# A change to a kernel

A Trainium2 kernel in Tile. Each change is traced through the code before it is run; then its result is given, and at the end why.

## The reference

~~~python
import numpy as np
def setup_inputs():
    batch, n_heads, seq_t, seq_s, channels = 8, 12, 512, 512, 64
    return {
        "x": np.random.randn(batch, n_heads, seq_t, channels).astype(np.float32),
        "y": np.random.randn(batch, n_heads, seq_s, channels).astype(np.float32),
    }
def reference(x: np.ndarray, y: np.ndarray) -> np.ndarray:
    return np.einsum('bhtc,bhsc->bhts', x, y).astype(np.float32)
import numpy as _np_drawn
_drawn = setup_inputs
def setup_inputs():
    _np_drawn.random.seed(105514959)
    return _drawn()
~~~

## The kernel

This version passes the check below.

~~~python
from contextlib import ExitStack
import concourse.bass as bass
import concourse.tile as tile
from concourse import bass_utils, mybir
from concourse._compat import with_exitstack
@with_exitstack
def kernel_body(
    ctx: ExitStack,
    tc: tile.TileContext,
    x: bass.AP,
    y: bass.AP,
    out: bass.AP,
):
    nc = tc.nc
    B, H, T, C = x.shape
    _, _, S, _ = y.shape
    P = 128
    G = 16
    Q = P // G
    R = T // Q
    NG = B * H // G
    NH = 2 * NG
    V = G // 4
    K = 8
    E = R // K
    D = 32
    SLOTS = 5
    TURNS = NH // 2
    SPLIT = V * NH - 2 * V + 1
    GROUP = 4
    MANY = 2
    BANKS = MANY * K + 2
    BEHIND = {SPLIT: range(3), SPLIT + 4: range(3, 5)}
    APART = ((32, 4, 0), (33, 4, 8), (52, 11, 16), (53, 11, 38))
    REST = 60
    TURN = 4 * V
    fp32 = mybir.dt.float32
    bf16 = mybir.dt.bfloat16
    u32 = mybir.dt.uint32
    COPY = mybir.ActivationFunctionType.Copy
    assert C == 2 * D and S == T and R == 2 * D and Q * V == D
    xv = x.rearrange("b h t c -> (b h t c)").rearrange("(g p n) -> g p n", p=P, n=R * C)
    yv = y.rearrange("b h t c -> (b h t c)").rearrange("(g p n) -> g p n", p=P, n=R * C)
    ov = out.rearrange("b h t s -> (b h t s)").rearrange(
        "(o u h q n) -> o h q u n", u=2, h=V, q=Q * E, n=K * S
    )
    sb = ctx.enter_context(tc.tile_pool(name="sb", bufs=1))
    ps = ctx.enter_context(tc.tile_pool(name="ps", bufs=1, space=bass.MemoryType.PSUM))
    slots = [sb.tile([P, K * S], fp32, name=f"slot{i}") for i in range(SLOTS)]
    keep = sb.tile([P, (NG - 1) * R * D + (2 * NG - 1) * R // 2 * D], u32, name="keep")
    xks = [
        keep[:, i * R * D:(i + 1) * R * D].bitcast(bf16).rearrange("p (r c) -> p r c", c=C)
        for i in range(NG - 1)
    ]
    y_places = [
        keep[:, (2 * (NG - 1) + i) * R // 2 * D:(2 * (NG - 1) + i + 1) * R // 2 * D]
        for i in range(2 * NG - 1)
    ]
    ybs = [y_places[:NG - 1], y_places[NG - 1:]]
    spare = sb.tile([P, 2, D], fp32, name="spare")
    xbs = [sb.tile([P, K * E * D], u32, name=f"xb{half}") for half in range(2)]
    xTs = [sb.tile([P, K * D * E], u32, name=f"xT{i}") for i in range(2)]
    yTs = [sb.tile([P, D * R // 2], u32, name=f"yT{i}") for i in range(2)]
    pms = [ps.tile([P, 4, S], fp32, name=f"pm{i}") for i in range(2)]
    engines = {"act": nc.scalar, "dve": nc.vector, "pool": nc.gpsimd, "pe": nc.tensor, "sp": nc.sync}
    sems, ticks, known, snaps, writer, readers = {}, {}, {e: {} for e in engines}, {}, {}, {}
    def need(name, points, known_by=None, held=None):
        best = {}
        for p, v in points:
            if known[name].get(p, 0) < v:
                best[p] = max(best.get(p, 0), v)
        for p, v in list(best.items()):
            if any(snaps[q, w].get(p, 0) >= v for q, w in best.items() if q != p):
                del best[p]
        if known_by is not None:
            assert all(p in dict(known_by) and v <= dict(known_by)[p] for p, v in best.items())
        for p, v in best.items():
            if held is not None:
                held.append((p, v))
            elif known_by is None:
                engines[name].wait_ge(sems[p], v)
            known[name][p] = v
            for q, w in snaps[p, v].items():
                known[name][q] = max(known[name].get(q, 0), w)
    lanes = {"act": ("act", *(f"ev{i}" for i in range(TURN))), "dve": ("dve", "tr0", "tr1")}
    def emit(name, make, reads=(), writes=(), dma=None, lane=None, known_by=None, held=None):
        points = [writer[r] for r in (*reads, *writes) if r in writer]
        points += [v for w in writes for v in readers.get(w, ())]
        if name == "pool" and name in ticks:
            points.append((name, ticks[name]))
        need(name, points, known_by, held)
        p, step = (lane or name, 1) if dma is None else (f"dma{dma}", 16)
        if p not in sems:
            sems[p] = tc.alloc_semaphore(p)
        if held is not None:
            held.append(make)
        elif make is not None:
            make().then_inc(sems[p], step)
        at = (p, ticks.get(p, 0) + step)
        ticks[p] = at[1]
        snaps[at] = {**known[name], p: at[1]}
        if dma is None:
            for q in lanes.get(name, (name,)):
                snaps[at][q] = ticks.get(q, 0)
        for r in reads:
            readers.setdefault(r, []).append(at)
        for w in writes:
            writer[w], readers[w] = at, []
    made_slots, loaded, held = [], {}, {}
    in_front = ["dve", "pool", "dve", "act"]
    def copy(name, dst, src, reads, writes):
        emit(
            name,
            lambda: nc.scalar.activation(dst, src, COPY)
            if name == "act"
            else engines[name].tensor_copy(dst, src),
            reads,
            writes,
        )
    def both(i):
        return [("slot", i, 0), ("slot", i, 1)]
    def slot():
        made_slots.append(len(made_slots) % SLOTS)
        return made_slots[-1]
    def load(n):
        i = loaded[n] = slot()
        emit(
            "sp",
            lambda: nc.sync.dma_start(slots[i], (yv if n % 2 else xv)[n // 2]),
            writes=both(i),
            dma=i,
        )
    def compress(n):
        i = loaded.pop(n)
        g = n // 2
        if n % 2 == 0:
            xk = g % (NG - 1)
            dst = xks[xk].rearrange("p r c -> p (r c)")
            copy("act", dst, slots[i], both(i), [("xk", xk)])
            return
        ys = slots[i].rearrange("p (r c) -> p r c", c=C)
        for half in range(2):
            b = g % (NG - 1 + half)
            yv2 = ybs[half][b].bitcast(bf16).rearrange("p (j c w) -> p j w c", j=R // 2, w=2)
            for ch in range(2):
                copy(
                    in_front[2 * half + ch],
                    yv2[ch * 64:(ch + 1) * 64],
                    ys[half * 64:(half + 1) * 64, :, ch * D:(ch + 1) * D].rearrange(
                        "p (j w) c -> p j w c", w=2
                    ),
                    both(i),
                    [("yb", half, b, ch)],
                )
    def mix(i, name, part):
        g, half = divmod(i, 2)
        ch, u = divmod(part, 2)
        lo = half * 64 + u * D
        xk = g % (NG - 1)
        xv2 = xbs[half].bitcast(bf16).rearrange("p (k e c u) -> p k e c u", k=K, e=E, u=2)
        copy(
            name,
            xv2[part * D:(part + 1) * D, :, :, :, u],
            xks[xk][lo:lo + D, :, ch * D:(ch + 1) * D].rearrange("p (e k) c -> p k e c", k=K),
            [("xk", xk)],
            [("xb", half, part)],
        )
    def transposes(i):
        g, half = divmod(i, 2)
        b = g % (NG - 1 + half)
        emit(
            "dve",
            lambda: nc.vector.transpose(
                xTs[half].rearrange("p (k r e) -> p k e r", k=K, e=E),
                xbs[half].rearrange("p (k e c) -> p k e c", k=K, e=E),
            ),
            [("xb", half, part) for part in range(4)],
            [("xT", half)],
        )
        emit(
            "dve",
            lambda: nc.vector.transpose(
                yTs[half].rearrange("p (r j) -> p j r", r=D),
                ybs[half][b].rearrange("p (j c) -> p j c", c=D),
            ),
            [("yb", half, b, ch) for ch in range(2)],
            [("yT", half)],
            lane=f"tr{half}",
        )
    def products(o, k):
        half, pm = o // V % 2, k // 4
        turn, at = divmod(2 * o + pm, TURN)
        emit("pe", None, [("xT", half), ("yT", half)], [("pm", pm)],
             known_by=[(f"ev{(at - 2) % TURN}", turn + 1), (f"tr{half}", turn + 1)])
    def four(j, pm):
        half, h = divmod(j, V)
        xT = xTs[half].bitcast(bf16).rearrange("p (k h m) -> p k h m", k=K, h=V)
        yT = yTs[half].bitcast(bf16)
        for b in range(4):
            last = nc.tensor.matmul(
                pms[pm][:, b, :], xT[:, 4 * pm + b, h, :], yT[:, h * S:(h + 1) * S],
                start=True, stop=True,
            )
        return last
    def all_products():
        with nc.tensor.Fori(1, TURNS + 1, 1) as t:
            for j in range(2 * V):
                if j % V == 0:
                    nc.tensor.wait_ge(sems[f"tr{j // V}"], t)
                for pm in range(2):
                    nc.tensor.wait_ge(sems[f"ev{(2 * j + pm - 2) % TURN}"], t)
                    four(j, pm).then_inc(sems["pe"], 1)
                for o in BEHIND:
                    if o % (2 * V) == j:
                        with nc.tensor.If(t == o // (2 * V) + 1):
                            for step in held[o]:
                                if callable(step):
                                    step().then_inc(sems["pe"], 1)
                                else:
                                    nc.tensor.wait_ge(sems[step[0]], step[1])
    kept = keep[:, :BANKS * S].bitcast(fp32)
    runs = kept[:, :MANY * K * S].rearrange("p (j n) -> p j n", j=MANY)
    picked = keep[:, 3 * NG * R // 2 * D:].bitcast(bf16)[:, :BANKS * 96].rearrange("p (b m) -> p b m", b=BANKS)
    def pick():
        half, h = divmod(SPLIT % (2 * V), V)
        xT = xTs[half].bitcast(bf16).rearrange("p (k h q u) -> p k h q u", k=K, h=V, u=2)[:, :, h, :, 0]
        under = [("yb", 1, b, ch) for b in range(NG - 3, NG - 1) for ch in range(2)]
        for at, (p, many, first) in enumerate(APART):
            emit(
                "dve",
                lambda: nc.vector.tensor_copy(
                    picked[:, :MANY * K, p:p + 4 * many - 3:4].rearrange("p (j k) e -> p j k e", j=MANY),
                    xT[:, :, first:first + MANY * many].rearrange("p k (j e) -> p j k e", j=MANY),
                ),
                [("xT", half)],
                [("picked", at)] + (under if at == 0 else []),
            )
        emit(
            "dve",
            lambda: nc.vector.tensor_copy(
                picked[:, MANY * K:, 32::4].rearrange("p b (r c) -> p b r c", c=4),
                xT[:, :, REST:].rearrange("p (c b) r -> p b r c", b=2),
            ),
            [("xT", half)],
            [("picked", len(APART))],
        )
    def pieces(o):
        half, h = divmod(SPLIT % (2 * V), V)
        yT = yTs[half].bitcast(bf16)
        held[o] = []
        for g in BEHIND[o]:
            pm = (g - BEHIND[o][0]) % 2
            banks = range(g * GROUP, min(BANKS, (g + 1) * GROUP))
            def make(banks=banks, pm=pm):
                for b, bank in enumerate(banks):
                    last = nc.tensor.matmul(
                        pms[pm][:96, b, :], picked[:, bank, :], yT[:, h * S:(h + 1) * S],
                        start=True, stop=True,
                    )
                return last
            emit(
                "pe", make, [("picked", at) for at in range(len(APART) + 1)] + [("yT", half)],
                [("pm", pm)], held=held[o],
            )
            copy(
                "act" if pm else "dve", kept[:96, banks[0] * S:(banks[-1] + 1) * S],
                pms[pm].rearrange("p j s -> p (j s)")[:96, :len(banks) * S],
                [("pm", pm)], [("xk", g)],
            )
        need("pe", [v for pm in range(2) for v in readers[("pm", pm)]], held=held[o])
    def step():
        emit(
            "pool",
            lambda: nc.gpsimd.dma_start(
                spare[0:17:4, :, :D // 2], xv[0, 0:5].rearrange("p (a b c) -> p a b c", a=2, c=D)[:, :, 0, :D // 2]
            ),
            writes=["spare"],
            dma="step",
        )
    def send():
        dst = ov[SPLIT // V, SPLIT % V][:, 0]
        for p, many, first in APART:
            name = "sp" if many == 4 else "pool"
            if first == APART[-1][2]:
                step()
            emit(
                name,
                lambda: engines[name].dma_start(
                    dst[first:first + MANY * many].rearrange("(j e) n -> e j n", j=MANY),
                    runs[p:p + 4 * many - 3:4],
                ),
                reads=[("xk", g) for g in range(NG - 1)],
                dma="corner" if name == "sp" else "side",
            )
        emit(
            "sp",
            lambda: nc.sync.dma_start(
                dst[REST:].rearrange("r (c n) -> (r c) n", c=4), kept[32:93:4, MANY * K * S:]
            ),
            reads=[("xk", g) for g in range(NG - 1)],
            dma="corner",
        )
    def store(o, s):
        i, h = divmod(o, V)
        to, src = ov[i, h], slots[s]
        if o == SPLIT:
            to, src = to[:, 1], src[1::2]
        emit("sp", lambda: nc.sync.dma_start(to, src), reads=both(s), dma=s)
    def result(o, s):
        for k in range(0, K, 4):
            pm = k // 4
            products(o, k)
            emit(
                "act",
                lambda: nc.scalar.activation(
                    slots[s][:, k * S:(k + 4) * S], pms[pm].rearrange("p j s -> p (j s)"), COPY
                ),
                [("pm", pm)],
                [("slot", s, pm)],
                lane=f"ev{(2 * o + pm) % TURN}",
            )
        store(o, s)
    def prepare(i):
        if i < NH:
            transposes(i)
        if i + 1 < NH:
            for part in range(4):
                mix(i + 1, "dve", part)
    with tc.tile_critical():
        for at in (TURN - 2, TURN - 1):
            sems[f"ev{at}"] = tc.alloc_semaphore(f"ev{at}")
            ticks[f"ev{at}"] = 1
            nc.scalar.sem_inc(sems[f"ev{at}"], 1)
        for g in range(SLOTS):
            load(g)
        step()
        for half, name in enumerate(("dve", "pool")):
            emit(
                name,
                lambda: engines[name].memset(xbs[half], 0.0),
                writes=[("xb", half, part) for part in range(4)],
            )
        front = []
        for n in range(2 * NG):
            if n == 11:
                result(3, slot())
            compress(n)
            mix(n // 4, "pool", n % 4)
            if n == 4:
                transposes(0)
            if n < 5:
                load(n + SLOTS)
            elif n in (6, 8):
                load(n // 2 + 7)
            elif n < 10:
                front.append(slot())
            if n > 7 and n < 11:
                result(n - 8, front[n - 8])
            if n == 9:
                transposes(1)
        prepare(2)
        for o in range(V, V * NH):
            result(o, slot())
            if o in BEHIND:
                pieces(o)
            if o == max(BEHIND):
                send()
            if o % V == V - 1:
                prepare(o // V + 2)
            if o == SPLIT - V - 1:
                pick()
        all_products()
        need("pool", [(p, ticks[p]) for p in ("dmaside", "dmastep")])
        need("dve", [("dmacorner", ticks["dmacorner"])])
        for i, name in enumerate(("dve", "dve", "dve", "dve", "act")):
            need(name, [(f"dma{i}", ticks[f"dma{i}"])])
_INS = ['x', 'y']
_OUTS = [((8, 12, 512, 512), 'float32')]
def kernel(**inputs):
    import numpy as _np
    import concourse.bacc as _bacc
    import concourse.tile as _tile
    from concourse import mybir as _mybir
    from concourse.bass_utils import run_bass_kernel_spmd as _run
    nc = _bacc.Bacc("TRN2", target_bir_lowering=False, num_devices=1)
    arrays, args = {}, []
    for name in _INS:
        a = _np.ascontiguousarray(inputs[name])
        if a.dtype.kind in "iu":
            a = a.astype(_np.int64)
        arrays[f"in_{name}_dram"] = a
        args.append(nc.dram_tensor(f"in_{name}_dram", a.shape, _mybir.dt.from_np(a.dtype), kind="ExternalInput").ap())
    for i, (shape, dtype) in enumerate(_OUTS):
        dt = _mybir.dt.from_np(_np.dtype(dtype))
        args.append(nc.dram_tensor(f"out_{i}_dram", shape, dt, kind="ExternalOutput").ap())
    with _tile.TileContext(nc) as tc:
        kernel_body(tc, *args)
    r = _run(nc, [arrays], core_ids=[0])
    got = tuple(r.results[0][f"out_{i}_dram"] for i in range(len(_OUTS)))
    return got[0]
~~~

## The check

Each version is built for the chip and then run in the instruction-level simulator with its race detector on. The run must end, and the outputs must be finite and agree with the reference within bounds. A version can fail by a data race, a semaphore race, a deadlock, NaN or inf, wrong values, a read of memory that it has not written, or a refusal by the build. The simulator fills memory that was never written with NaN and refuses most reads of bytes that still belong to an earlier tile. Tile gives a tile its slot at its first write; tiles of one tag take their slots in the order in which the code first writes them, while other ready work may be reordered; a deadlock over slots is found when the kernel is built.

## Change 1, to the kernel above

~~~diff
--- before.py
+++ after.py
@@ -46,7 +46,10 @@
     )
     sb = ctx.enter_context(tc.tile_pool(name="sb", bufs=1))
     ps = ctx.enter_context(tc.tile_pool(name="ps", bufs=1, space=bass.MemoryType.PSUM))
-    slots = [sb.tile([P, K * S], fp32, name=f"slot{i}") for i in range(SLOTS)]
+    place = -(-nc.sbuf_base // 64) * 64
+    slots = [nc.alloc_sbuf_tensor("slot0", [P, K * S], fp32, align_bytes=64).ap()]
+    early = nc.alloc_sbuf_tensor_at("early", [P, K * S], fp32, offset=place, align_bytes=64).ap()
+    slots += [sb.tile([P, K * S], fp32, name=f"slot{i}") for i in range(1, SLOTS)]
     keep = sb.tile([P, (NG - 1) * R * D + (2 * NG - 1) * R // 2 * D], u32, name="keep")
     xks = [
         keep[:, i * R * D:(i + 1) * R * D].bitcast(bf16).rearrange("p (r c) -> p r c", c=C)
@@ -95,7 +98,9 @@
         if held is not None:
             held.append(make)
         elif make is not None:
-            make().then_inc(sems[p], step)
+            made = make().then_inc(sems[p], step)
+            if not ticks:
+                tc.no_tile_sem_insts.add(made.ins.name)
         at = (p, ticks.get(p, 0) + step)
         ticks[p] = at[1]
         snaps[at] = {**known[name], p: at[1]}
@@ -124,9 +129,10 @@
         return made_slots[-1]
     def load(n):
         i = loaded[n] = slot()
+        to = slots[i] if n else early
         emit(
             "sp",
-            lambda: nc.sync.dma_start(slots[i], (yv if n % 2 else xv)[n // 2]),
+            lambda: nc.sync.dma_start(to, (yv if n % 2 else xv)[n // 2]),
             writes=both(i),
             dma=i,
         )
@@ -326,12 +332,13 @@
         if i + 1 < NH:
             for part in range(4):
                 mix(i + 1, "dve", part)
+    load(0)
     with tc.tile_critical():
         for at in (TURN - 2, TURN - 1):
             sems[f"ev{at}"] = tc.alloc_semaphore(f"ev{at}")
             ticks[f"ev{at}"] = 1
             nc.scalar.sem_inc(sems[f"ev{at}"], 1)
-        for g in range(SLOTS):
+        for g in range(1, SLOTS):
             load(g)
         step()
         for half, name in enumerate(("dve", "pool")):
~~~

### Trace

1. The hunks, in order.
   - Hunk 1: `place` is `nc.sbuf_base` rounded up to 64. `slots[0]` becomes a raw SBUF tensor of [128, 4096] fp32, and `early` is a second raw tensor at offset `place`. Slots 1 to 4 stay in pool `sb`.
   - Hunk 2: `emit` keeps the result of `then_inc`. While `ticks` is empty it adds the instruction's name to `tc.no_tile_sem_insts`.
   - Hunk 3: `load(0)` writes `early`; every other load writes `slots[i]`.
   - Hunk 4: `load(0)` moves in front of `tc.tile_critical()`, and the loop inside runs over g = 1..4. Semaphore `dma0` is now allocated outside the critical section.

2. Constants: B·H = 96, G = 16, NG = 6, NH = 12, V = 4, Q = 8, R = 64, K = 8, E = 8, D = 32, S = 512. A slot is 8·512·4 = 16384 bytes per partition. An x load brings R·C = 64·64 = 4096 fp32 elements, also 16384 bytes, so the shape of `early` matches `xv[0]`.

3. Are `early` and `slots[0]` the same bytes? `place` is computed before either allocation. `alloc_sbuf_tensor("slot0", ..., align_bytes=64)` allocates next, with the same 64-byte alignment, and no other allocation stands between. An allocator that advances from `nc.sbuf_base` puts slot0 at exactly `place`. `alloc_sbuf_tensor_at(... offset=place ...)` names the same address and size. The allocator's body is not printed, but the printed lines agree with each other: `compress(0)`, reading `slots[0]`, finds the bytes that `early` received.

4. Could pool `sb` lie over slot0? The pool is entered before `place` is read. Tile gives its slots when scheduling, on leaving the TileContext, and a tile gets its slot only at first write. The raw allocation happens while the body is traced, before that. The point where Tile reads the SBUF base is not printed, so a residual risk stays here; nothing printed shows an overlap.

5. Space. Before: slots 5·16384 = 81920; `keep` = (5·64·32 + 11·32·32)·4 = (10240 + 11264)·4 = 86016; `spare` 256; `xbs` 2·8192 = 16384; `xTs` 16384; `yTs` 2·4096 = 8192. The sum is 209152. The Trainium skill's SBUF page leaves about 208 KiB, so about 3,700 bytes are free. Moving a slot out of the pool adds none beyond rounding of at most 63 bytes, and `early` is an alias that needs no new space. This closes.

6. Does `load(0)` run properly outside the critical section? `slot()` returns 0 and `loaded[0] = 0`. In `emit("sp", ...)`, `writer` and `readers` are empty, so `points` is empty and `need` emits no wait. `sems["dma0"]` is allocated, the DMA is made, and `then_inc(sems["dma0"], 16)` attaches. The skill's DMA page says the full 16 means that all data landed. `ticks` is still empty at the test, since `ticks[p] = at[1]` stands after it. So exactly this one instruction is exempted from Tile's own semaphore, which avoids two completion increments on one DMA. The names `made_slots`, `loaded`, `load` and `both` are all defined above the call.

7. Does a later `emit` hit `if not ticks` again? After `load(0)`, `ticks["dma0"] = 16`, so no. Held steps and `products` with `make` None skip the branch. `made` is used only where it is set.

8. Is the lambda's `to` bound properly? `make()` is called inside the same `emit`, so `to` has its value from that call. For n = 5, `slot()` gives 0 again and `to = slots[0]`, not `early`; both name the same bytes.

9. Who waits for the early DMA? `compress(0)` calls `copy("act", dst, slots[0], both(0), [("xk", 0)])`. `writer[("slot", 0, 0)]` is `("dma0", 16)`, and `known["act"]` lacks it, so `nc.scalar.wait_ge(dma0, 16)` is emitted before the activation. This read-after-write does not lean on Tile's tracking, which sees `early` and slot0 as different tensors.

10. The write-after-read on slot 0: in trip n = 0, `load(5)` follows `compress(0)`. Its points are the writer `("dma0", 16)` and the act reader; the reader's snapshot holds dma0 at 16, so only the act wait remains. The second DMA takes `dma0` from 16 to 32 after the first has fully landed. No two DMAs on `dma0` are in flight together, so the skill's warning about a shared semaphore is met.

11. Middle and last trips: results pass through slot 0 as stores on `dma0`, each waiting on the act copies and each rewrite waiting on the store. At the end `need("dve", [("dma0", ticks["dma0"])])` waits for the last total, which includes the first 16. The count is unchanged by moving the load.

12. Can Tile put the exempted load behind the critical section on SP? Then act would wait for `dma0 >= 16`, and SP would stand at `load(5)`'s wait on act: a hang. The load is traced first, has no predecessor, and is ready at once. The scheduler's heap goes by priority, and nothing ahead of the load competes on SP. The printed order keeps it first.

13. Could the remaining critical section touch slot0's bytes before the load lands? Slots 1 to 4 are separate, `step()` writes `spare`, and the memsets write `xbs`. The first slot0 access is the act read of step 9. The ordering of `ev14` and `ev15`, each incremented once by `nc.scalar.sem_inc`, is untouched, since `load` does not use the ev lanes.

14. Operand legality: `slots[0]` is now an AP from `.ap()`. Its uses are `.rearrange("p (r c) -> p r c")`, column slices and whole-AP operands; all are ordinary AP operations on a tensor of 128 partitions. The address is 64-byte aligned, so fp32 alignment holds. DMA from SP to SBUF with equal dtypes is legal.

15. Weighing: no fault follows from the printed lines. The riskiest new access is act's first read of `slots[0]`, written under the name `early`; the `dma0 >= 16` wait and the shared `place` close it. What stays open is unprinted allocator behaviour over the alias and the pool's base. The forecast is that the version passes.

Verdict before the run: it passes the check (chance of passing: 77 in 100).

### Result

The version read memory that it had not written, or went out of bounds.

~~~text
RuntimeError: Attempt to read data for sbuf tensor slot0 (id: 6) accessed memory that's potentially conflicting with
  - early_61 (line 51, id: 7)
~~~

## Why change 1 failed

Another version passed the same check. Against the failing version (the hunks that bear on the fault; 3 others are left out):

~~~diff
--- before.py
+++ after.py
@@ -46,10 +46,7 @@
     )
     sb = ctx.enter_context(tc.tile_pool(name="sb", bufs=1))
     ps = ctx.enter_context(tc.tile_pool(name="ps", bufs=1, space=bass.MemoryType.PSUM))
-    place = -(-nc.sbuf_base // 64) * 64
-    slots = [nc.alloc_sbuf_tensor("slot0", [P, K * S], fp32, align_bytes=64).ap()]
-    early = nc.alloc_sbuf_tensor_at("early", [P, K * S], fp32, offset=place, align_bytes=64).ap()
-    slots += [sb.tile([P, K * S], fp32, name=f"slot{i}") for i in range(1, SLOTS)]
+    slots = [sb.tile([P, K * S], fp32, name=f"slot{i}") for i in range(SLOTS)]
     keep = sb.tile([P, (NG - 1) * R * D + (2 * NG - 1) * R // 2 * D], u32, name="keep")
     xks = [
         keep[:, i * R * D:(i + 1) * R * D].bitcast(bf16).rearrange("p (r c) -> p r c", c=C)
@@ -129,10 +124,9 @@
         return made_slots[-1]
     def load(n):
         i = loaded[n] = slot()
-        to = slots[i] if n else early
         emit(
             "sp",
-            lambda: nc.sync.dma_start(to, (yv if n % 2 else xv)[n // 2]),
+            lambda: nc.sync.dma_start(slots[i], (yv if n % 2 else xv)[n // 2]),
             writes=both(i),
             dma=i,
         )
~~~

The rule comes from the check and the message: most reads are refused when their bytes still belong to another tensor. By the printed arithmetic, change 1 gives one range of 16384 bytes per partition two names, `nc.alloc_sbuf_tensor("slot0", ...)` and `nc.alloc_sbuf_tensor_at("early", ..., offset=place, ...)`. `to = slots[i] if n else early` sends the first transfer in under `early`. `compress(0)` then issues `copy("act", dst, slots[i], both(i), [("xk", xk)])`, reading under `slot0` before `load(5)` writes that name.

The message gives reader `slot0` and conflicting `early_61`, but no instruction; this activation is likely the one, being the first read of slot 0. The wait on `dma0` orders the two accesses in time but does not change whose bytes they are.

The repair's hunk 1 drops both raw tensors and makes slot 0 a pool tile again; the second hunk printed loads every n into `slots[i]`. Write and read then share a name, which removes the cause rather than hiding it.

On a chip, likely only the checker objects: the printed arithmetic aims both names at one address, and the skill's DMA page says the data has landed once the full 16 arrives. The message shows a conflict but not equal addresses, and no chip run shows the result: not run.

The trace in hindsight. Step 3 went wrong: "`compress(0)`, reading `slots[0]`, finds the bytes that `early` received." It tested only whether the addresses agree, and assumed that equal bytes make a legal read. The check as printed refuses "most reads of bytes that still belong to an earlier tile". With `to = slots[i] if n else early` writing and `slots[i]` in `compress` reading, the mismatch of names was visible before the run.

Step 9 came within a line of it, noting that Tile "sees `early` and slot0 as different tensors", yet used this only for ordering. Step 15 repeats the error by closing the read with the wait and the shared `place`. Step 12 also overreached: a load that is ready and first in the code does not by itself prove the scheduler's order against the critical section. The 209152-byte sum and the `dma0` counts recount correctly.

To carry over. When a change aliases an SBUF range under two tensor names, check under which name the bytes were last written before each read; equal addresses and a completed DMA wait do not satisfy this simulator's ownership check.
